# A change to a kernel

A Trainium2 kernel in raw Bass. Each change is traced through the code before it is run; then its result is given, and at the end why.

## The inputs

From the reference program:

~~~python
D_MODEL = 1024
BATCH = 1
SEQ = 256
DEPTH = 2
DEC_BATCH = 8
DEC_SEQ = 16
PAST_LEN = 128
CHUNK = 64
N_META = 16
MIX_WIDTH = D_MODEL
ATTN_WIDTH = MIX_WIDTH // 2
POOL_WIDTH = MIX_WIDTH - ATTN_WIDTH
HEAD_DIM = 64
N_HEADS = ATTN_WIDTH // (2 * HEAD_DIM)
POOL_WINDOWS = (2, 4, 8, 16)
N_POOL_GROUPS = len(POOL_WINDOWS)
POOL_GROUP_WIDTH = POOL_WIDTH // N_POOL_GROUPS
POOL_STATE = max(POOL_WINDOWS) - 1
IN_COLS = 3 * ATTN_WIDTH + POOL_WIDTH
N_EXPERTS = 16
N_EXPERT_GROUPS = 4
EXPERTS_PER_GROUP = N_EXPERTS // N_EXPERT_GROUPS
TOP_K = 2
D_EXPERT = D_MODEL // 2
Q_BLOCK = 128
ALPHA = (2 * DEPTH) ** 0.25
BETA = (8 * DEPTH) ** -0.25
LN_EPS = 1e-5
kernel_name = 'hybrid_stream_diffattn_pool_grouped_moe'
_drawn_inputs = setup_inputs
def setup_inputs(seed: int = 0) -> dict:
    key = jax.random.key(seed)
    ks = jax.random.split(key, 24)
    f32 = jnp.float32
    def nrm(k, shape, scale):
        return jax.random.normal(k, shape, f32) * scale
    v_col_scale = jnp.ones((IN_COLS,), f32).at[2 * ATTN_WIDTH:3 * ATTN_WIDTH].set(BETA)
    return {
        'x_prompt': nrm(ks[0], (BATCH, SEQ, D_MODEL), 1.0),
        'x_sample': nrm(ks[1], (DEC_BATCH, DEC_SEQ, D_MODEL), 1.0),
        'cache_k': nrm(ks[2], (DEPTH, DEC_BATCH, PAST_LEN, N_HEADS, 2 * HEAD_DIM), 1.0),
        'cache_v': nrm(ks[3], (DEPTH, DEC_BATCH, PAST_LEN, N_HEADS, 2 * HEAD_DIM), BETA),
        'state_pool': nrm(ks[4], (DEPTH, DEC_BATCH, POOL_STATE, POOL_WIDTH), 1.0),
        'meta_tokens': nrm(ks[5], (N_META, D_MODEL), 1.0),
        'ln_in_g': 1.0 + nrm(ks[6], (D_MODEL,), 0.05),
        'ln_in_b': nrm(ks[7], (D_MODEL,), 0.02),
        'w_in': nrm(ks[8], (DEPTH, D_MODEL, IN_COLS), D_MODEL ** -0.5) * v_col_scale,
        'lambda_qk': nrm(ks[9], (DEPTH, 4, HEAD_DIM), 0.1),
        'subln_w': 1.0 + nrm(ks[10], (DEPTH, 2 * HEAD_DIM), 0.05),
        'w_pool': nrm(ks[11], (DEPTH, N_POOL_GROUPS, POOL_GROUP_WIDTH, POOL_GROUP_WIDTH), POOL_GROUP_WIDTH ** -0.5),
        'pool_scale': 1.0 + nrm(ks[12], (DEPTH, POOL_WIDTH), 0.1),
        'w_out': nrm(ks[13], (DEPTH, MIX_WIDTH, D_MODEL), MIX_WIDTH ** -0.5 * BETA),
        'ln1_g': 1.0 + nrm(ks[14], (DEPTH, D_MODEL), 0.05),
        'ln1_b': nrm(ks[15], (DEPTH, D_MODEL), 0.02),
        'router_w': nrm(ks[16], (D_MODEL, N_EXPERTS), D_MODEL ** -0.5),
        'router_b': nrm(ks[17], (N_EXPERTS,), 0.01),
        'w_gate': nrm(ks[18], (DEPTH, N_EXPERTS, D_MODEL, D_EXPERT), D_MODEL ** -0.5),
        'w_up': nrm(ks[19], (DEPTH, N_EXPERTS, D_MODEL, D_EXPERT), D_MODEL ** -0.5),
        'w_down': nrm(ks[20], (DEPTH, N_EXPERTS, D_EXPERT, D_MODEL), D_EXPERT ** -0.5 * BETA),
        'ln2_g': 1.0 + nrm(ks[21], (DEPTH, D_MODEL), 0.05),
        'ln2_b': nrm(ks[22], (DEPTH, D_MODEL), 0.02),
    }
def setup_inputs(seed=0):
    import zlib
    import numpy as np
    out = dict(_drawn_inputs(seed))
    spreads = {}
    factors = {}
    for name, (base, spread) in spreads.items():
        noise = np.random.default_rng([zlib.crc32(name.encode()), seed]).standard_normal(out[name].shape)
        drawn = base * np.exp(spread * noise) if base else spread * noise
        out[name] = __import__('jax').numpy.asarray(drawn.astype(out[name].dtype))
    for name, factor in factors.items():
        out[name] = (out[name] * factor).astype(out[name].dtype)
    return out
~~~

## The kernel

This version passes the check below. Parts that the changes do not touch are left out, as marked.

~~~python
from contextlib import ExitStack
import numpy as np
import concourse.bass as bass
from concourse import mybir
F32 = mybir.dt.float32
F32R = mybir.dt.float32r
I32 = mybir.dt.int32
U32 = mybir.dt.uint32
ALU = mybir.AluOpType
ACT = mybir.ActivationFunctionType
X = mybir.AxisListType.X
DEPTH, D, NMETA, SEQ, DB, DS, PAST = 2, 1024, 16, 256, 8, 16, 128
P = 128
KT = D // P
HEADS, HD = 4, 64
AW = HEADS * 2 * HD
NTOK = NMETA + SEQ + DB * DS
WIDE = NTOK + 2
TC = [16, 144, 272, 0]
TN = [128, 128, 128, 16]
DEC = TC[2]
NE, NG, EPG = 16, 4, 4
# ... lines 23 to 29 left out
GROUP = (3, 2, 1, 0)
# ... lines 31 to 38 left out
C_ID, C_LN, C_HALF, C_EARLY = 0, 128, 128 + 16 * NORMS, 130 + 16 * NORMS
C_TRI = C_EARLY
# ... lines 41 to 43 left out
C_SUB, C_SCALE, C_RW, C_RB, C_END = (C_POOL + n for n in (64, 66, 74, 202, 218))
def columns(v):
    return v.reshape(-1, P).T
def table(inputs):
# ... lines 48 to 50 left out
    for q, (g, b) in enumerate(norms):
        c[:, C_LN + 16 * q:C_LN + 16 * q + KT] = columns(np.asarray(g))
        c[:, C_LN + 16 * q + KT:C_LN + 16 * q + 2 * KT] = columns(np.asarray(b))
    c[:, C_SUB:C_SUB + DEPTH] = np.asarray(inputs["subln_w"]).T
    scale = np.asarray(inputs["pool_scale"]).reshape(DEPTH, NG, P)[:, list(GROUP)]
    c[:, C_SCALE:C_SCALE + 4 * DEPTH] = columns(scale)
    c[:, C_RW:C_RW + KT * NE] = np.asarray(inputs["router_w"]).reshape(KT, P, NE).transpose(1, 0, 2).reshape(P, KT * NE)
# ... lines 58 to 97 left out
for _h in range(HEADS):
    CHUNKS_AT[3 * _h].append(chunk_of(U_, _h))
    CHUNKS_AT[3 * _h + 1].append(chunk_of(V_, _h))
    CHUNKS_AT[max(3 * _h - 2, -1)].append(chunk_of(Q_, _h))
    CHUNKS_AT[max(3 * _h - 1, -1)].append(chunk_of(K_, _h))
# ... lines 103 to 105 left out
def transposed_tasks(l):
    n = len(UNITS[l])
    out = [("state", 0, "act")]
    for j in range(n + 4):
        h = j // 3
        if j == n + 2 and l == 0:
            out.append(("meta_av", 12, "dve"))
        if h < HEADS:
            out += [[], [("u", h, "act")], [("v", h, "act")]][j % 3]
        if j in POOLED_AT:
            out.append(("pm", POOLED_AT[j], "act"))
        if 2 <= j < n + 2:
            out.append(("w", j - 2, "dve"))
        if 4 <= j:
            out.append(("o", j - 4, "act"))
# ... lines 121 to 127 left out
def program(nc, t, o):
    ctx = ExitStack()
    with ctx:
# ... lines 131 to 139 left out
        PS = ctx.enter_context(nc.psum_tensor("PS", [P, 8, 512], F32))
        ring = sb("ring", [P, SLOTS, CH])
        H = sb("H", [P, 4, D])
        FT = sb("FT", [P, KT, WIDE])
        QK = sb("QK", [P, 2 * HEADS * NTOK])
        CT = sb("CT", [P, C_END - 0])
        M = sb("M", [P, 7216])
        N = sb("N", [P, 4885])
# ... lines 148 to 152 left out
        stats = sb("stats", [P, 4, 16])
# ... lines 154 to 156 left out
        ident, tri, ones = (CT[:, c:c + P] for c in (C_ID, C_TRI, C_ONE))
# ... lines 158 to 199 left out
        rwg, rwb = sb("rwg", [P, KT, NE]), sb("rwb", [P, KT, NE])
        rw_sum, rw_all = sb("rw_sum", [P, 2, NE]), sb("rw_all", [P, 2, NE])
        offset, lgt, mean_rstd = sb("offset", [P, NE]), sb("lgt", [P, NE]), sb("mean_rstd", [P, 4])
        rw = CT[:, C_RW:C_RW + KT * NE].rearrange("p (k e) -> p k e", k=KT)
# ... lines 204 to 207 left out
        w_hi = [rounded(f"w_hi{i}", buf, at, SUB) for i, (buf, at) in
# ... lines 209 to 211 left out
        FThi = rounded("FThi", "ring", 5 * CH, KT * WIDE)[:, :].rearrange("p (k n) -> p k n", k=KT)
        FTlo = rounded("FTlo", "FT", 0, KT * WIDE)[:, :].rearrange("p (k n) -> p k n", k=KT)
        diag = [N[:, 1536 + 128 * i:1664 + 128 * i] for i in range(4)]
        wo_hi = [rounded(f"wo_hi{i}", "ring", s * CH, CH)[:, :].rearrange("p (k n) -> p k n", k=KT)
                 for i, s in enumerate((1, 4))]
        XOq = rounded("XOq", "QK", 0, 2 * NTOK)[:, :].rearrange("p (k n) -> p k n", k=2)
        XOhi = rounded("XOhi", "FT", 0, KT * WIDE)[:, :].rearrange("p (k n) -> p k n", k=KT)
# ... lines 219 to 234 left out
        zeros = H[64:P, 3, :]
        SUM_BANKS = [5, 2, 0, 5]
        TURN_BANKS = [(4, 7), (2, 3), (5, 6), (1, 1)]
# ... lines 238 to 243 left out
        xs = nc.dram_tensor("xs", (NTOK, D), F32, kind="Internal").ap()
        ys = [nc.dram_tensor(f"ys{l}", (2 * NTOK, D), F32, kind="Internal").ap() for l in range(DEPTH)]
# ... lines 246 to 252 left out
        dve_step, pool_step, act_step = sem("dve_step"), sem("pool_step"), sem("act_step")
        ln_var, ln_rstd, z_done, h_done = sem("ln_var"), sem("ln_rstd"), sem("z_done"), sem("h_done")
# ... lines 255 to 282 left out
        h_scaled, mean_done = sem("h_scaled"), sem("mean_done")
        zeros_set, ys_zero = sem("zeros_set"), sem("ys_zero")
        share_ps, share_in = sem("share_ps"), sem("share_in")
        end_hi, h_turned, first_kept = sem("end_hi"), sem("h_turned"), sem("first_kept")
# ... lines 287 to 297 left out
        h_gained, diag_done, bias_hi, shift_in = (
            sem("h_gained"), sem("diag_done"), sem("bias_hi"), sem("shift_in"))
# ... lines 300 to 309 left out
        def w_chunk(m):
            h, c = m // 4, m % 4
            lo = w_lo[:, h * CH:(h + 1) * CH]
            return (a.rearrange("p (k n) -> p k n", k=KT)[:, :, c * P:(c + 1) * P] for a in (ring[:, h, :], lo))
        def first_column(l, m):
            return NMETA if m % 4 == Q_ and l + 1 == DEPTH else 0
        def wp(n):
            return wp_hi[n % 4][:, :].rearrange("p (k e) -> p k e", k=KT)
# ... lines 318 to 320 left out
        def wo(half, quarter):
            k = slice(2 * quarter, 2 * quarter + 2)
            c = OUT_SLOT[half] * CH
            return (ring[:, OUT_SLOT[half], :].rearrange("p (k n) -> p k n", k=KT)[:, k, :], wo_hi[half][:, k, :],
                    w_lo[:, c:c + CH].rearrange("p (k n) -> p k n", k=KT)[:, k, :])
# ... lines 326 to 350 left out
        def ln_count(q, n):
            return sum(len(order(p)) for p in range(q)) + n + 1
# ... lines 353 to 357 left out
        LN2 = [2, 4]
        TURNED = [0, 4, 8, 8]
        DVE_TURNS = 4
        def sum_count(l, n):
            return sum(len(order(LN2[m])) for m in range(l)) + n + 1
# ... lines 363 to 366 left out
        def turn_at(n, k):
            return k % 4 * P + (k // 4 * NMETA if n == 3 else 0)
        def turn_rows(n, half, rows):
            at = turn_at(n, 4 * half)
            rows_wide = PS[:, TURN_BANKS[n][half], :].rearrange("p (k n) -> p k n", k=4)
            return rows_wide[:, :, at:at + rows]
# ... lines 373 to 377 left out
        def _(sp):
# ... lines 379 to 432 left out
            sp.dma_start(H[:, 0, :], t["x_prompt"][0, 0:P, :]).then_inc(x_in[0], 16)
            sp.dma_start(H[:, 1, :], t["x_prompt"][0, P:2 * P, :]).then_inc(x_in[1], 16)
            sp.dma_start(H[0:NMETA, 3, :], t["meta_tokens"]).then_inc(x_in[3], 16)
            sp.dma_start(H[:, 2, :], t["x_sample"].rearrange("b t n -> (b t) n")).then_inc(x_in[2], 16)
            for l in range(DEPTH):
# ... lines 438 to 449 left out
                for half, s in enumerate(OUT_SLOT):
                    sp.wait_ge(proj_ps, 16 * l + 1 + max(POS[4 * s + c] for c in range(4)))
                    load(s, t["w_out"][l, :, 512 * half:512 * half + 512].rearrange("(k p) n -> p k n", p=P))
                    if l == 0:
                        if half == 0:
                            sp.wait_ge(zeros_set, 1)
                        sp.dma_start(ys[half][0:768, :].rearrange("(a p) n -> p a n", p=64),
                                     zeros.unsqueeze(1).broadcast_to([64, 12, D])).then_inc(ys_zero, 16)
# ... lines 458 to 472 left out
                    sp.dma_start(gb_two[:, k, :], row.partition_broadcast(P)).then_inc(gb_in, 16)
            for j in tiles_of(DEPTH - 1):
                dst = o["y_prompt"][0, P * j:P * (j + 1), :] if j < 2 else o["y_sample"].rearrange("b t n -> (b t) n")
                if j < 2:
                    sp.wait_ge(h_done, ln_count(LN2[-1], j))
                    sp.dma_start(dst, H[:, j, :]).then_inc(y_out, 16)
                    continue
                for half in range(2):
                    sp.wait_ge(h_done, ln_count(LN2[-1], j) + half)
                    sp.dma_start(dst[:, 512 * half:512 * (half + 1)], H[:, j, 512 * half:512 * (half + 1)]
                                 ).then_inc(y_out, 16)
            sp.wait_ge(y_out, 64)
        @block.tensor
        def _(pe):
            def chunk(s, use):
                pe.wait_ge(landed[s], 16 * (use + 1))
            def keep_busy(count, bank, at):
                for _ in range(count):
                    pe.matmul(PS[:, bank, at:at + P], ident, ident, start=True, stop=True, skip_group_check=True)
            def turn_z(n):
                j = order(0)[n]
                pe.wait_ge(z_done, n + 1)
                if n >= 2:
                    pe.wait_ge(hx_dve, n - 1)
                    pe.wait_ge(hx_act, n - 1)
                for ks in (range(DVE_TURNS), range(DVE_TURNS, KT)):
                    for k in ks:
                        bank, at = turned_at(0, n, k)
                        mm = pe.transpose(PS[:, bank, at:at + TN[j]], Z2[n % 2][0:TN[j], k * P:(k + 1) * P],
                                          ident[0:TN[j], 0:TN[j]])
                    mm.then_inc(hx_ps, 1)
            def turn_sum(l, n):
                q = LN1[l]
                j = order(q)[n]
                pe.wait_ge(res_done, 4 * l + n + 1)
                pe.wait_ge(hx_dve, TURNED[q] + n)
                pe.wait_ge(hx_act, TURNED[q] + n)
                for ks in (range(DVE_TURNS), range(DVE_TURNS, KT)):
                    for k in ks:
                        bank, at = turned_at(q, n, k)
                        mm = pe.transpose(PS[:, bank, at:at + TN[j]], H[0:TN[j], j, k * P:(k + 1) * P],
                                          ident[0:TN[j], 0:TN[j]])
                    mm.then_inc(hx_ps, 1)
            def turn_h(l, n):
                j = order(LN2[l])[n]
                pe.wait_ge(h_gained, n + 1)
# ... lines 519 to 524 stand in the diff
                                   diag[n][0:TN[j], 0:TN[j]], start=True, stop=True)
                mm.then_inc(h_turned, 1)
            def logits(l, n):
                j, q = order(LN1[l])[n], LN1[l]
                pe.wait_ge(hx_dve, TURNED[q] + n + 1)
                pe.wait_ge(hx_act, TURNED[q] + n + 1)
                if n >= 1:
                    pe.wait_ge(ex_done, 4 * l + n)
                for k in range(KT):
                    mm = pe.matmul(PS[0:TN[j], 4, 0:NE], FT[:, k, TC[j]:TC[j] + TN[j]], rwg[:, k, :], start=(k == 0),
                                   stop=(k == KT - 1))
                mm.then_inc(lg_ps, 1)
            def rank(l, n):
                tiles = order(LN1[l])
                j = tiles[n]
                bank = rank_bank(l, n)
                pe.wait_ge(ex_done, 4 * l + n + 1)
                if n >= 1:
                    pe.wait_ge(rank_read, 4 * l + n)
                if n + 1 == len(tiles):
                    keep_busy(5, bank, 2 * P)
                pe.wait_ge(mask_done, 4 * l + n)
                for m in range(n):
                    i = tiles[m]
                    pe.matmul(PS[0:TN[j], bank, 64:64 + NE], ones[0:TN[i], 0:TN[j]], mask[0:TN[i], i, :], start=(m == 0),
                              stop=False)
                pe.wait_ge(mask_done, 4 * l + n + 1)
                pe.matmul(PS[0:TN[j], bank, 64:64 + NE], tri[0:TN[j], 0:TN[j]], mask[0:TN[j], j, :], start=(n == 0),
                          stop=True).then_inc(rank_ps, 1)
            def index_part(l, n, bank, wide):
                tiles = order(LN1[l])
                j = tiles[n]
                if wide:
                    pe.wait_ge(shared, 4 * l + n + 1)
                c = slice(0, (3 if wide else 2) * NE)
                for k in range(2):
                    mm = pe.matmul(PS[:, bank, c], hot[k][0:TN[j], j, :], vals[0:TN[j], j, k, c],
                                   start=(n == 0 and k == 0), stop=(n == len(tiles) - 1 and k == 1),
                                   skip_group_check=True)
                return mm
            def last_share(l):
                last = len(order(LN1[l])) - 1
                for n in (last - 1, last):
                    j = order(LN1[l])[n]
                    pe.wait_ge(shared, 4 * l + n + 1)
                    for k in range(2):
# ... lines 571 to 578 left out
            def term(n, a, b, c, start=False, stop=False):
                for k in range(KT):
                    mm = pe.matmul(PS[:, n % 2, c], a[:, k, :], b[:, k, c], start=(start and k == 0),
                                   stop=(stop and k == KT - 1))
                return mm
            def first_two(l):
                if l > 0:
                    pe.wait_ge(comb, 3 * l)
                    keep_busy(4, TURN_BANKS[2][0], 0)
# ... lines 588 to 633 left out
            def state_turned(l):
                bank = task_bank(l, TASK[l]["state", 0])
                pe.wait_ge(state_in, 16 * (l + 1))
                for g in range(4):
                    mm = pe.transpose(PS[:, bank, g * 120:(g + 1) * 120], spin[0:120, g * P:(g + 1) * P],
                                      ident[0:120, 0:120])
                mm.then_inc(task_ps, 1)
            def rows_turned(l, kind, h):
# ... lines 642 to 644 left out
                for y, x in enumerate((1, 2) if kind == "u" else range(4)):
                    mm = pe.transpose(PS[0:TN[x], bank, y * P:(y + 1) * P], src[:, TC[x]:TC[x] + TN[x]], ident)
# ... lines 647 to 687 left out
            def w_blocks(l, i):
# ... lines 689 to 691 left out
                if kind == "frames1" or kind == "frames0":
                    nb = 2 if kind == "frames1" else 1
                    for k in range(nb):
                        pe.transpose(PS[:, bank, k * P:(k + 1) * P], Wt[:, NMETA + k * P:NMETA + (k + 1) * P], ident)
                    mm = pe.transpose(PS[0:NMETA, bank, nb * P:(nb + 1) * P], Wt[:, 0:NMETA], ident)
                elif kind == "decode":
                    for k in range(2):
                        mm = pe.transpose(PS[:, bank, k * P:(k + 1) * P], Wt[:, k * P:(k + 1) * P], ident)
                else:
                    for g in range(HEADS):
                        mm = pe.transpose(PS[0:NMETA, bank, g * NMETA:(g + 1) * NMETA],
                                          Wt[0:NMETA, g * NMETA:(g + 1) * NMETA], ident[0:NMETA, 0:NMETA])
# ... lines 704 to 736 left out
            def o_turned(l, i):
                bank = task_bank(l, TASK[l]["o", i])
                pe.wait_ge(o_scaled, BASE[l] + i + 1)
                if UNITS[l][i][0] == "meta":
                    for g in range(HEADS):
                        mm = pe.transpose(PS[:, bank, g * NMETA:(g + 1) * NMETA], Om[:, g, :],
                                          ident[0:NMETA, 0:NMETA])
                else:
                    mm = pe.transpose(PS[:, bank, 0:P], Osb[i % 2], ident)
# ... lines 746 to 830 left out
            def first_x(l, n):
                tiles = order(LN1[l])
                j = tiles[n]
                pe.wait_ge(h_done, ln_count(LN1[l], n))
                pe.wait_ge(seat0_done, 4 * l + n + 1)
                for k in range(KT):
                    mm = pe.matmul(PS[:, 2 + k // 4, k % 4 * P:(k % 4 + 1) * P], H[0:TN[j], j, k * P:(k + 1) * P],
                                   seat0[0:TN[j], j, :], start=(n == 0 and k % 4 == 0), stop=(n + 1 == len(tiles)),
                                   skip_group_check=True)
                    if n + 1 == len(tiles) and k == KT // 2 - 1:
                        mm.then_inc(xt_half_ps, 1)
                return mm
            def keys_turned(l, heads):
                pe.wait_ge(res_done, 4 * l + len(order(LN1[l])) - 1)
                for h in heads:
# ... lines 846 to 848 left out
                    for x in range(4):
                        mm = pe.transpose(PS[0:TN[x], bank, x * P:(x + 1) * P], kT[:, h, TC[x]:TC[x] + TN[x]], ident)
# ... lines 851 to 874 left out
            def moe_round(l, rb, r, seated):
                def turn_x(i, par):
# ... lines 877 to 881 left out
                    for k in range(KT):
                        mm = pe.transpose(PS[:, 2 + k // 4, k % 4 * P:(k % 4 + 1) * P],
                                          xg[par][:, k * P:(k + 1) * P], ident)
# ... lines 885 to 916 left out
                def turn_hid(i, par, first):
# ... lines 918 to 921 left out
                    for k in range(4):
                        mm = pe.transpose(PS[:, 4, k * P:(k + 1) * P], hid[:, k * P:(k + 1) * P], ident)
# ... lines 924 to 963 left out
                def seats_turned():
                    pe.wait_ge(seat_end_done, l + 1)
                    for e in range(2):
                        for j in tiles_of(l):
                            mm = pe.transpose(PS[:, 2 + e, j * P:j * P + TN[j]], seat_end[e][0:TN[j], j, :],
                                              ident[0:TN[j], 0:TN[j]])
                    mm.then_inc(spread_ps, 1)
                def end_sum(n, e):
                    j = order(LN2[l])[n]
# ... lines 973 to 981 left out
                def end_sums():
# ... lines 983 to 990 left out
                    for n in range(2, len(order(LN2[l]))):
# ... lines 992 to 1077 left out
        def _(dve):
# ... lines 1079 to 1087 left out
            def ln_front(q, j):
                n = TN[j]
                st = stats[0:n, j, :]
                for half in range(2):
                    c = did(dve.bn_stats(st[:, 6 * half:6 * half + 6], H[0:n, j, half * 512:(half + 1) * 512]))
# ... lines 1093 to 1095 left out
            def ln_z(n):
                j = order(0)[n]
                rows = TN[j]
                st = stats[0:rows, j, :]
# ... lines 1100 to 1102 left out
                dve.tensor_scalar(Z2[n % 2][0:rows], H[0:rows, j, :], st[:, 12:13], st[:, 15:16], ALU.subtract,
                                  ALU.mult).then_inc(z_done, 1)
            def ln_h_gain(q, n, out):
# ... lines 1106 to 1108 left out
                return did(dve.scalar_tensor_tensor(out, H[0:TN[j], j, :], stats[0:TN[j], j, 12:13],
                                                    gb[0:TN[j], 0, :], ALU.subtract, ALU.mult))
            def ln_h_shift(q, n, src, gained_at):
                j = order(q)[n]
                after(gained_at)
                dve.scalar_tensor_tensor(H[0:TN[j], j, :], src, stats[0:TN[j], j, 15:16], gb[0:TN[j], 1, :], ALU.mult,
                                         ALU.add).then_inc(h_done, 1)
            def turned_h(n):
                j = order(0)[n]
                dve.wait_ge(hx_ps, 2 * n + 1)
                if n == 0:
                    dve.wait_ge(early_in, 16)
                for k in range(DVE_TURNS):
                    c = C_LN + k
                    bank, at = turned_at(0, n, k)
                    last = dve.tensor_scalar(FT[:, k, TC[j]:TC[j] + TN[j]], PS[:, bank, at:at + TN[j]],
                                             CT[:, c:c + 1], CT[:, c + KT:c + KT + 1], ALU.mult, ALU.add)
                last.then_inc(hx_dve, 1)
# ... lines 1127 to 1133 left out
            def router_gained(l):
                q = LN1[l]
                for out, c in ((rwg, C_LN + 16 * q), (rwb, C_LN + 16 * q + KT)):
                    last = did(dve.tensor_tensor(out[:, :, :], rw, CT[:, c:c + KT].unsqueeze(2).broadcast_to([P, KT, NE]),
# ... lines 1138 to 1143 left out
            def offsets(l, n):
# ... lines 1145 to 1148 left out
                then(dve.tensor_tensor(mean_rstd[p, j:j + 1], stats[p, j, 12:13], stats[p, j, 15:16], ALU.mult))
# ... lines 1150 to 1254 left out
            def choose(l, n, offset_at, placed_at, between=None):
# ... lines 1256 to 1260 left out
                then(dve.scalar_tensor_tensor(lgt[p], PS[p, 4, 0:NE], stats[p, j, 15:16], offset[p], ALU.mult,
# ... lines 1262 to 1489 left out
            def sum_added(l, n, accum_out):
                j = order(LN2[l])[n]
# ... lines 1492 to 1494 left out
                h = H[0:TN[j], j, :].rearrange("p (b n) -> p b n", b=2)
                return dve.scalar_tensor_tensor(h, PS[0:TN[j], bank:bank + 2, :], 1.0, h, ALU.mult,
                                                ALU.add, accum_out=accum_out)
            def mean_taken(l, n):
                j = order(LN2[l])[n]
                st = stats[0:TN[j], j, :]
# ... lines 1501 to 1503 left out
                dve.tensor_scalar(st[:, 13:14], st[:, 12:13], -1.0 / D, None, ALU.mult).then_inc(mean_done, 1)
            def gained_here(l, n):
                j = order(LN2[l])[n]
                p = slice(0, TN[j])
                if n == 0:
                    dve.wait_ge(gb_in, 32 * (LN2[l] + 1))
                dve.wait_ge(mean_done, sum_count(l, n))
                dve.wait_ge(ln_var, ln_count(LN2[l], n))
                dve.scalar_tensor_tensor(H[p, j, :], H[p, j, :], stats[p, j, 13:14], gb_two[p, 0, :], ALU.add,
                                         ALU.mult).then_inc(h_gained, 1)
            def bias_rest(l):
                b = C_LN + 16 * LN2[l] + KT
                dve.wait_ge(bias_hi, 1)
                dve.tensor_tensor(FTlo[:, :, NTOK:WIDE], CT[:, b:b + KT].unsqueeze(2).broadcast_to([P, KT, 2]),
                                  FThi[:, :, NTOK:WIDE].bitcast(F32), ALU.subtract).then_inc(ft_lo[l + 1], 1)
            def rows_finished(l):
                dve.wait_ge(h_turned, 4)
                dve.wait_ge(ln_rstd, ln_count(LN2[l], 3))
                for n, j in enumerate(tiles_of(l + 1)):
                    dve.scalar_tensor_tensor(H[:, j, :], H[:, j, :], stats[:, j, 15:16], gb_two[:, 1, :], ALU.mult,
                                             ALU.add).then_inc(h_done, 2 if n == 2 else 1)
            def gained(l, n):
                j = order(LN2[l])[n]
                p = slice(0, TN[j])
                if n == 0:
                    dve.wait_ge(gb_in, 32 * (LN2[l] + 1))
                dve.wait_ge(mean_done, sum_count(l, n))
                return did(dve.scalar_tensor_tensor(gained_rows[n % 2][p], H[p, j, :], stats[p, j, 13:14],
                                                    gb_two[p, 0, :], ALU.add, ALU.mult))
            def shifted(l, n, c, parts=(slice(0, D),)):
                j = order(LN2[l])[n]
                p = slice(0, TN[j])
                after(c)
                dve.wait_ge(ln_rstd, ln_count(LN2[l], n))
                for d in parts:
                    dve.scalar_tensor_tensor(H[p, j, d], gained_rows[n % 2][p, d], stats[p, j, 15:16],
                                             gb_two[p, 1, d], ALU.mult, ALU.add).then_inc(h_done, 1)
            def turned_rest(l, n):
                j = order(LN2[l])[n]
                c = slice(TC[j], TC[j] + TN[j])
                dve.wait_ge(ft_hi, 4 * (l + 1) + n + 1)
                for half, bank in enumerate(TURN_BANKS[n]):
                    k = slice(4 * half, 4 * half + 4)
                    last = dve.tensor_tensor(FTlo[:, k, c], turn_rows(n, half, TN[j]),
                                             FThi[:, k, c].bitcast(F32), ALU.subtract)
                last.then_inc(ft_lo[l + 1], 1)
            def other_rounds(l, rb, R):
                for n in range(len(tiles_of(l))):
                    sum_added(l, n, None).then_inc(sum_kept[l], 1)
                    if n == 0:
                        dve.wait_ge(sum_kept[l], 1)
                        dve.sem_inc(first_kept, 1)
                dve.wait_ge(sum_kept[l], len(tiles_of(l)))
                with dve.Fori(1, R) as r:
                    reseat(l, rb, r)
                    moe_round(l, rb, r, False)
                dve.wait_ge(rest_in[l], 32 * len(tiles_of(l)))
                dve.memset(PS[:, :, :], 0.0).then_inc(sum_kept[l], 1)
                dve.wait_ge(sum_kept[l], len(tiles_of(l)) + 1)
            def closing(l):
# ... lines 1564 to 1575 stand in the diff
                gained_here(l, 0)
                mean_taken(l, 2)
                gained_here(l, 1)
                mean_taken(l, 3)
                gained_here(l, 2)
                gained_here(l, 3)
                w_split(l + 1, 0)
                for n in range(3):
                    turned_rest(l, n)
                bias_rest(l)
                turned_rest(l, 3)
                w_split(l + 1, 1)
                w_split(l + 1, 2)
                w_split(l + 1, 3)
                rows_finished(l)
            w_read = {}
            then(dve.memset(lam[:, 6:7], EPS))
            then(dve.memset(qz[:, :, :, :, :].rearrange("p h c o t -> p (h c o t)"), 0.0))
            for n, j in enumerate(order(0)):
                dve.wait_ge(x_in[j], 16)
                ln_front(0, j)
                if n >= 1:
                    ln_z(n - 1)
                if n >= 2:
                    turned_h(n - 2)
# ... lines 1601 to 1609 stand in the diff
            dve.wait_ge(lq_in, 16)
            l4 = lq.rearrange("p l (i d) -> p l i d", i=4)
            for l in range(DEPTH):
                then(dve.tensor_tensor(l4[:, l, 0:4:2, :], l4[:, l, 0:4:2, :], l4[:, l, 1:4:2, :], ALU.mult))
                last = dve.tensor_reduce(lam[:, 2 + 2 * l:4 + 2 * l], l4[:, l, 0:4:2, :], X, ALU.add)
                last.then_inc(lam_sum, 1)
            for n in range(4):
                h = H[0:TN[order(0)[n]], order(0)[n], :]
                ln_h_shift(0, n, h, ln_h_gain(0, n, h))
                if n == 1:
                    w_split(0, 3)
            dve.wait_ge(consts_in, 16)
            dve.wait_ge(lam_exp, 1)
            for l in range(DEPTH):
                then(dve.tensor_tensor(lam[:, l:l + 1], lam[:, 3 + 2 * l:4 + 2 * l], lam[:, 2 + 2 * l:3 + 2 * l],
                                       ALU.subtract))
                then(dve.tensor_scalar(lam[:, l:l + 1], lam[:, l:l + 1], -LAM_INIT[l], None, ALU.add))
                then(dve.tensor_scalar(cols[:, l:l + 1], CT[:, C_SUB + l:C_SUB + l + 1], 1.0 - LAM_INIT[l], None,
                                       ALU.mult))
            rb = 0
            for l in range(DEPTH):
                dve.memset(WTz, 0.0)
                qz_filled(l, 0)
                w_split(l, 4)
                units = len(UNITS[l])
                for j in range(16):
                    if j % 3 == 2 and j < 9:
                        qz_filled(l, j // 3 + 1)
                    if 4 <= j:
                        o_scale(l, j - 4)
                    for m in CHUNKS_AT.get(j, ()):
                        if POS[m] + 3 < 16:
                            w_split(l, POS[m] + 3)
                    for half, part in WO_AT.get(j, ()):
                        wo_split(l, half, part)
                    if j < units:
                        front(l, j)
                    if 2 <= j < units + 2:
                        w_copied(l, j - 2)
                    if 1 <= j <= units:
                        back(l, j - 1)
                    if j == 4:
                        router_gained(l)
                q = LN1[l]
                tiles = order(q)
                for n, j in enumerate(tiles):
# ... lines 1656 to 1658 left out
                    st = stats[0:rows, j, :]
                    last = n + 1 == len(tiles)
                    c = did(dve.scalar_tensor_tensor(H[0:rows, j, :], H[0:rows, j, :], ALPHA,
# ... lines 1662 to 1665 left out
                    if last:
                        dve.tensor_scalar(st[:, 12:13], st[:, 13:14], 1.0 / D, None, ALU.mult).then_inc(last_mean, 1)
# ... lines 1668 to 1679 left out
                    dve.wait_ge(ln_rstd, ln_count(q, n))
# ... lines 1681 to 1705 left out
        def _(act):
# ... lines 1707 to 1709 left out
            def load_ck(l, h):
                if h > 0:
                    act.wait_ge(score_ps, BASE[l] + 3 * h)
                elif l > 0:
                    act.wait_ge(h_gained, 4)
                act.dma_start(M[:, 0:1024], t["cache_k"][l, h]).then_inc(ck_in, 16)
            def load_cv(l, h):
                if h > 0:
                    act.wait_ge(cv_used, HEADS * l + h)
                elif l > 0:
                    act.wait_ge(h_done, ln_count(LN2[l - 1], 3))
                act.dma_start(M[:, 1024:2048], t["cache_v"][l, h]).then_inc(cv_in, 16)
            def turned_sum(q, n):
                j = order(q)[n]
                act.wait_ge(hx_ps, 2 * (TURNED[q] + n) + 2)
                bank, _ = turned_at(q, n, DVE_TURNS)
                act.activation(FT[:, DVE_TURNS:KT, TC[j]:TC[j] + TN[j]],
                               PS[:, bank, :].rearrange("p (k n) -> p k n", k=KT - DVE_TURNS)[:, :, 0:TN[j]], ACT.Copy
                               ).then_inc(hx_act, 1)
            def turned_h(n):
                j = order(0)[n]
                act.wait_ge(hx_ps, 2 * n + 2)
                for k in range(DVE_TURNS, KT):
                    c = C_LN + k
                    bank, at = turned_at(0, n, k)
                    last = act.activation(FT[:, k, TC[j]:TC[j] + TN[j]], PS[:, bank, at:at + TN[j]],
                                          ACT.Identity, bias=CT[:, c + KT:c + KT + 1], scale=CT[:, c:c + 1])
                last.then_inc(hx_act, 1)
            def ft_split(q, n):
                j = order(q)[n]
                c = slice(TC[j], TC[j] + TN[j])
                act.wait_ge(hx_dve, TURNED[q] + n + 1)
                act.wait_ge(hx_act, TURNED[q] + n + 1)
                act.activation(FThi[:, :, c], FT[:, :, c], ACT.Copy).then_inc(ft_hi, 1)
            def w_split(l, rb, n):
                m = CHUNK_ORDER[n]
                h = m // 4
                if all(POS[4 * h + c] >= n for c in range(4)):
                    act.wait_ge(landed[h], 16 * (dense_use(h, l, rb) + 1))
                if n >= 4:
                    act.wait_ge(proj_ps, 16 * l + n - 3)
                act.activation(wp(n), list(w_chunk(m))[0], ACT.Copy).then_inc(wp_hi_done, 1)
            def squared_rows(l, n):
                j = order(LN2[l])[n]
                p = slice(0, TN[j])
                act.wait_ge(mean_done, sum_count(l, n))
                if n >= 1:
                    act.wait_ge(ln_var, ln_count(LN2[l], n - 1))
                act.activation(square_rows[p], H[p, j, :], ACT.Square, bias=stats[p, j, 13:14], accum_out=stats[p, j, 14:15]).then_inc(ln_var, 1)
            def squared_last(l, j):
                p = slice(0, TN[j])
                act.wait_ge(last_mean, l + 1)
                act.activation(square_rows[p], H[p, j, :], ACT.Square, scale=-1.0, bias=stats[p, j, 12:13],
                               accum_out=stats[p, j, 14:15]).then_inc(ln_var, 1)
            def diagonal(l, n):
# ... lines 1765 to 1770 stand in the diff
                b = C_LN + 16 * LN2[l] + KT
                act.activation(FThi[:, :, NTOK:WIDE], CT[:, b:b + KT].unsqueeze(2).broadcast_to([P, KT, 2]), ACT.Copy
                               ).then_inc(bias_hi, 1)
            def turned_hi(l, n):
                j = order(LN2[l])[n]
                c = slice(TC[j], TC[j] + TN[j])
                act.wait_ge(h_turned, 4 * l + n + 1)
                for half, bank in enumerate(TURN_BANKS[n]):
                    k = slice(4 * half, 4 * half + 4)
                    last = act.activation(FThi[:, k, c], turn_rows(n, half, TN[j]),
                                          ACT.Copy)
                last.then_inc(ft_hi, 1)
            def proj(l, m):
                h, c, n = m // 4, m % 4, POS[m]
                act.wait_ge(proj_ps, 16 * l + n + 1)
                if c == V_ and h > 0:
                    act.wait_ge(task_ps, TASK_BASE[l] + TASK[l]["v", h - 1] + 1)
                dst = {Q_: qT[:, h, :], K_: kT[:, h, :], V_: vT, U_: D4[:, h, :]}[c]
                at = slice(first_column(l, m), NTOK)
                if l > 0:
                    act.activation(shift_cols[:, n:n + 1], PS[:, n % 2, NTOK:NTOK + 1], ACT.Copy).then_inc(shift_in, 1)
                    act.wait_ge(shift_in, n + 1)
                    act.activation(dst[:, at], PS[:, n % 2, at], ACT.Identity,
                                   bias=shift_cols[:, n:n + 1]).then_inc(proj_sb, 1)
                else:
                    act.activation(dst[:, at], PS[:, n % 2, at], ACT.Copy).then_inc(proj_sb, 1)
            def task(l, kind, n):
                i = TASK[l][kind, n]
                act.wait_ge(task_ps, TASK_BASE[l] + i + 1)
                return 4 + i % 2, emptied(l, i)[1]
            def state_kept(l):
                bank, _ = task(l, "state", 0)
                act.activation(stT, PS[:, bank, 0:480].rearrange("p (g n) -> p g n", g=4),
                               ACT.Copy).then_inc(task_act, 1)
            def k_rows(l, heads):
                for h in heads:
                    c = slice(h * P, (h + 1) * P)
                    bank = key_bank(l)
                    act.wait_ge(k_turned, HEADS * l + h + 1)
                    act.activation(kout[:, 0:3, c], PS[:, bank, 0:384].rearrange("p (t e) -> p t e", t=3), ACT.Copy)
                    act.activation(kmeta[:, c], PS[0:NMETA, bank, 384:512], ACT.Copy).then_inc(k_kept, 1)
            def k_stored(l):
                act.wait_ge(k_kept, HEADS * (l + 1))
                act.dma_start(o["new_k_prompt"][l, 0, NMETA:].rearrange("(t p) h e -> p t (h e)", p=P),
                              kout[:, 0:2, :]).then_inc(k_out, 16)
# ... lines 1816 to 1819 left out
            def v_rows(l, h):
                bank, done = task(l, "v", h)
                dst = V[:, :, h * P:(h + 1) * P]
                act.activation(dst[:, 0:3, :], PS[:, bank, 0:384].rearrange("p (t e) -> p t e", t=3), ACT.Copy)
                act.activation(dst[0:NMETA, 3, :], PS[0:NMETA, bank, 384:512], ACT.Copy).then_inc(task_act, 1)
# ... lines 1825 to 1832 left out
            def u_rows(l, g):
# ... lines 1834 to 1836 left out
                else:
                    act.wait_ge(h_done, ln_count(LN2[l - 1], 3) if l else ln_count(0, 3))
                act.activation(uout, PS[:, bank, 0:256].rearrange("p (t e) -> p t e", t=2),
                               ACT.Copy).then_inc(task_act, 1)
# ... lines 1841 to 1845 left out
            def pooled(l, g):
                bank, _ = task(l, "pm", g)
                if g == 1:
                    act.activation(rw_all[:, :, :].rearrange("p k e -> p (k e)"), PS[:, bank, NTOK:NTOK + 2 * NE],
                                   ACT.Copy).then_inc(rw_in, 1)
                act.activation(D4[:, g, :], PS[:, bank, 0:NTOK], ACT.Copy,
                               scale=CT[:, C_SCALE + 4 * l + g:C_SCALE + 4 * l + g + 1]).then_inc(task_act, 1)
            def exps(l, i):
# ... lines 1854 to 1856 left out
                if kind == "meta":
                    xm = x[0:NMETA].rearrange("p m n -> p (m n)")[:, 0:128]
                    act.activation(xm, xm, ACT.Exp, scale=SCALE).then_inc(exp_done, 1)
# ... lines 1860 to 1862 left out
                for m in range(2):
                    last = act.activation(x[:, m, 0:n], x[:, m, 0:n], ACT.Exp, bias=sm[:, 2 + m:3 + m], scale=SCALE,
                                          accum_out=sm[:, 4 + m:5 + m])
                last.then_inc(exp_done, 1)
            def squared(l, i):
                if UNITS[l][i][0] == "meta":
                    bank, _ = task(l, "meta_av", i)
                    for g in range(HEADS):
                        last = act.activation(N[0:NMETA, P * g:P * g + P], PS[0:NMETA, bank, g * P:(g + 1) * P], ACT.Square,
                                              scale=P ** -0.5, accum_out=ssq[0:NMETA, 12 + g:13 + g])
                else:
# ... lines 1874 to 1876 left out
                    last = act.activation(squares, PS[:, 6 + i % 2, 0:P], ACT.Square, scale=P ** -0.5,
                                          accum_out=ssq[:, i:i + 1])
                last.then_inc(sq_done, 1)
            def mixed(l, i):
                kind, h = UNITS[l][i]
                bank, _ = task(l, "o", i)
                if kind == "meta":
                    last = act.activation(OT[:, :, 0:NMETA], PS[:, bank, 0:64].rearrange("p (h q) -> p h q", h=HEADS),
                                          ACT.Copy, scale=cols[:, l:l + 1])
                else:
                    c = {"frames0": TC[0], "frames1": TC[1], "decode": DEC}[kind]
                    last = act.activation(OT[:, h, c:c + P], PS[:, bank, 0:P], ACT.Copy, scale=cols[:, l:l + 1])
                last.then_inc(task_act, 1)
            def wo_split(l, rb, half, quarter):
# ... lines 1891 to 1898 left out
                act.activation(hi, w, ACT.Copy).then_inc(wo_hi_done, 1)
            def xo_split(l, what, task):
                x, hi, _ = xo(what)
                act.wait_ge(task_act, emptied(l, TASK[l][task])[1])
                act.activation(hi, x, ACT.Copy).then_inc(xo_hi, 1)
            def moe_round(l, rb, r, seated):
                E0 = 16 * (rb + r)
                def turned(i, par):
                    E = E0 + 2 * i + par
                    act.wait_ge(xt_ps, E + 1)
                    act.activation(x_hi[par][:, :].rearrange("p (b n) -> p b n", b=2), PS[:, 2:4, :], ACT.Copy
                                   ).then_inc(xt_hi, 1)
                def turned_half(half):
# ... lines 1912 to 1916 left out
                    act.activation(x_hi[0][:, c], PS[:, 2 + half, :], ACT.Copy
                                   ).then_inc(xt_half_hi if half == 0 else xt_hi, 1)
                def split_up(i, par, n, js):
                    E = E0 + 2 * i + par
                    for j in js:
# ... lines 1922 to 1929 left out
                        act.activation(w_hi[j][:, :], quarter(3 * par + n, j)[0], ACT.Copy).then_inc(up_hi, 1)
                def split_down(i, par, js, last=False):
                    E = E0 + 2 * i + par
                    for j in js:
# ... lines 1934 to 1940 left out
                        act.activation(w_hi[j][:, :], quarter(5 if par == 0 else 2, j)[0], ACT.Copy).then_inc(down_hi, 1)
# ... lines 1942 to 1945 left out
                def hid_turned(i, par, hi=h_hi):
                    E = E0 + 2 * i + par
                    act.wait_ge(ht_ps, E + 1)
                    act.activation(hi[:, :], PS[:, 4, :], ACT.Copy).then_inc(ht_hi, 1)
                def result(i, par, bank=5):
# ... lines 1951 to 1956 left out
                    act.activation(ob[par].rearrange("p (b n) -> p b n", b=2), PS[:, bank:bank + 2, :], ACT.Copy,
                                   scale=seat_gate[:, bass.ds(2 * i + par, 1)]).then_inc(o_sb, 1)
                def first_rounded():
                    act.wait_ge(down_used, 4 * (E0 + NE - 2) + 4)
                    act.activation(ob_hi[0][:, :].rearrange("p (b n) -> p b n", b=2), PS[:, 5:7, :], ACT.Copy,
                                   scale=seat_gate[:, NE - 2:NE - 1]).then_inc(end_hi, 1)
                def last_rounded(half):
                    c = slice(512 * half, 512 * half + 512)
                    act.wait_ge(half_end, 2 * l + 1 + half)
                    act.activation(ob_hi[1][:, c], PS[:, half, :], ACT.Copy, scale=seat_gate[:, NE - 1:NE]
# ... lines 1967 to 2013 left out
                if seated:
                    n = NTOK if l == 0 else P * len(tiles_of(l))
                    act.wait_ge(spread_ps, l + 1)
                    act.activation(spread[:, :, 0:n], PS[:, 2:4, 0:n], ACT.Copy).then_inc(spread_sb, 1)
# ... lines 2018 to 2061 left out
            turned_h(0)
            turned_h(1)
# ... lines 2064 to 2066 left out
            turned_h(2)
            ft_split(0, 2)
            w_split(0, rb, 1)
            turned_h(3)
# ... lines 2071 to 2172 left out
        def _(pool):
# ... lines 2174 to 2179 left out
            def ln_power(q, n):
                p = slice(0, TN[order(q)[n]])
                j = order(q)[n]
                pool.wait_ge(ln_var, ln_count(q, n))
                if q in LN1 and n + 1 == len(order(q)):
                    then(pool.tensor_scalar(stats[p, j, 14:15], stats[p, j, 14:15], 1.0 / D, EPS, ALU.mult, ALU.add))
                pool.tensor_tensor(stats[p, j, 15:16], stats[p, j, 14:15], half[p, 0:1], ALU.pow
                                   ).then_inc(ln_rstd, 1)
            def h_prepared(l):
                for j in tiles_of(l):
                    h = H[0:TN[j], j, :]
                    last = pool.tensor_scalar(h, h, ALPHA, 0.0, ALU.mult, ALU.add)
                last.then_inc(h_scaled, 1)
            def row_power(l, n):
                j = order(LN2[l])[n]
                st = stats[0:TN[j], j, :]
                pool.wait_ge(ln_var, ln_count(LN2[l], n))
                then(pool.tensor_scalar(st[:, 14:15], st[:, 14:15], 1.0 / D, EPS, ALU.mult, ALU.add))
                pool.tensor_tensor(st[:, 15:16], st[:, 14:15], half[0:TN[j], 0:1], ALU.pow).then_inc(ln_rstd, 1)
            def results_added(l):
                pool.wait_ge(h_scaled, l + 1)
                for k in range(2):
                    for j in order(LN2[l]):
                        if k == 1:
                            pool.wait_ge(y_in[j], 32 * l + 16)
                        pool.dma_start(H[0:TN[j], j, :], result_rows(l, k, j), accum_op=ALU.add).then_inc(y_in[j], 16)
            def rest_added(l):
                for k in range(2):
                    for j in tiles_of(l):
                        pool.dma_start(H[0:TN[j], j, :], result_rows(l, k, j), accum_op=ALU.add).then_inc(rest_in[l], 16)
# ... lines 2210 to 2271 left out
            def rows_out(l, n):
                j = order(LN1[l])[n]
                pool.wait_ge(h_done, ln_count(LN1[l], n))
                pool.dma_start(xs[P * j:P * j + TN[j], :], H[0:TN[j], j, :]).then_inc(xs_out, 16)
# ... lines 2276 to 2316 left out
            for l in range(DEPTH):
# ... lines 2318 to 2369 left out
                with pool.Else():
                    for j in tiles_of(l):
                        pool.wait_ge(y_in[j], 32 * (l + 1))
                    pool.dma_start(ys[l][0:768, :].rearrange("(a p) n -> p a n", p=64),
                                   zeros.unsqueeze(1).broadcast_to([64, 12, D])).then_inc(ys_again[l], 16)
# ... lines 2375 to 2384 left out
_OUTS = [("y_prompt", (1, SEQ, D)), ("y_sample", (DB, DS, D)),
# ... lines 2386 to 2389 left out
def layout(inputs):
    w, ck, cv = (np.asarray(inputs[n]) for n in ("w_in", "cache_k", "cache_v"))
    w4 = w.reshape(DEPTH, D, 4, HEADS, P).transpose(0, 1, 3, 2, 4).copy()
    w4[:, :, :, U_] = w4[:, :, list(GROUP), U_].copy()
    wo = np.asarray(inputs["w_out"]).copy()
    wo[:, AW:] = wo[:, AW:].reshape(DEPTH, NG, P, D)[:, list(GROUP)].reshape(DEPTH, AW, D)
    paired = {}
    for name in ("w_gate", "w_up"):
        e = np.asarray(inputs[name])
        paired[name] = np.ascontiguousarray(e.reshape(DEPTH, NE, KT // 2, 2, P, DE).transpose(0, 1, 2, 4, 3, 5)
# ... lines 2400 to 2424 left out
~~~

## The check

Each version is built for the chip and then run in the instruction-level simulator with its race detector on. The run must end, and the outputs must be finite and agree with the reference within bounds. A version can fail by a data race, a semaphore race, a deadlock, NaN or inf, wrong values, a read of memory that it has not written, or a refusal by the build. The simulator fills memory that was never written with NaN and refuses most reads of bytes that still belong to an earlier tile. The race detector takes semaphore waits and drains, with what follows from them, as order. Queue order serves between TensorE's matmuls and transposes, except in the row-tile case below; on another engine it does not order a compute instruction's write after an earlier compute instruction's read, whatever the distance. It also counts as data races, when nothing orders them, two engines on one PSUM bank and 32-partition quadrant, reads included; two matmuls from different row tiles of one tiling mode into one bank and quadrant; and two Pool instructions in which different Q7 cores both read or both write the same 16 partitions, the cores being counted from each operand's start partition. A wait on an engine's compute instruction covers its earlier compute instructions. Most reads of SBUF or PSUM bytes last written under another tensor's name are refused, padding included.

## Change 1, to the kernel above

~~~diff
--- before.py
+++ after.py
@@ -519,6 +519,13 @@
                 pe.wait_ge(diag_done, n + 1)
                 if n == 2:
                     pe.wait_ge(comb, 3 * (l + 1))
+                if TN[j] < P:
+                    for k in range(KT):
+                        at = turn_at(n, k)
+                        mm = pe.transpose(PS[:, TURN_BANKS[n][k // 4], at:at + TN[j]], H[0:TN[j], j, k * P:(k + 1) * P],
+                                          ident[0:TN[j], 0:TN[j]])
+                    mm.then_inc(h_turned, 1)
+                    return
                 for k in range(KT):
                     at = turn_at(n, k)
                     mm = pe.matmul(PS[:, TURN_BANKS[n][k // 4], at:at + TN[j]], H[0:TN[j], j, k * P:(k + 1) * P],
@@ -1564,12 +1571,13 @@
                 if l + 1 == DEPTH:
                     mean_taken(l, 0)
                     mean_taken(l, 1)
-                    gain_at = gained(l, 0)
+                    gain_at = [gained(l, 0), gained(l, 1)]
                     mean_taken(l, 2)
-                    for n in range(2):
-                        shifted(l, n, gain_at)
-                        gain_at = gained(l, n + 1)
-                    shifted(l, 2, gain_at, (slice(0, 512), slice(512, D)))
+                    shifted(l, 0, gain_at[0])
+                    shifted(l, 1, gain_at[1])
+                    dve.wait_ge(h_done, ln_count(LN2[l], 0))
+                    gain_at.append(gained(l, 2))
+                    shifted(l, 2, gain_at[2], (slice(0, 512), slice(512, D)))
                     return
                 mean_taken(l, 0)
                 mean_taken(l, 1)
@@ -1601,9 +1609,9 @@
             ln_z(3)
             turned_h(2)
             w_split(0, 0)
+            turned_h(3)
             for n in range(3):
                 ft_rest(0, n)
-            turned_h(3)
             w_split(0, 1)
             ft_rest(0, 3)
             w_split(0, 2)
@@ -1765,6 +1773,10 @@
                 j = order(LN2[l])[n]
                 p = slice(0, TN[j])
                 act.wait_ge(ln_rstd, ln_count(LN2[l], n))
+                if TN[j] < P:
+                    act.wait_ge(h_gained, n + 1)
+                    act.activation(H[p, j, :], H[p, j, :], ACT.Copy, scale=stats[p, j, 15:16]).then_inc(diag_done, 1)
+                    return
                 act.activation(diag[n][p, 0:TN[j]], ident[p, 0:TN[j]], ACT.Copy, scale=stats[p, j, 15:16]
                                ).then_inc(diag_done, 1)
             def bias_rounded(l):
~~~

### Trace

1. The hunks in order.
 - `turn_h`: for a tile with `TN[j] < P`, eight PE transposes of `H[0:TN[j], j, ...]` into `TURN_BANKS[n]`, then `h_turned` +1. They replace the matmuls against `diag[n]`.
 - `closing`, last layer: `gained(l, 1)` moves ahead of `mean_taken(l, 2)` and `shifted(l, 0)`; `shifted` takes its own step counts; a wait on `h_done` stands before `gained(l, 2)`. Buffers: `gained_rows[0..1]`, H.
 - DVE start: `turned_h(3)` moves ahead of `ft_rest(0, 0..2)`. Buffers: FT and the turn banks; semaphores `hx_ps`, `hx_dve`.
 - `diagonal`: for the short tile, a wait on `h_gained`, an in-place ACT scale of H by rstd, and `diag_done` +1, with no write of `diag[n]`.

2. Which n is the short tile? `TN = [128, 128, 128, 16]`, so j = 3. `turn_at` adds `k // 4 * NMETA` only for n == 3, and `TURN_BANKS[3] = (1, 1)`, so the meta tile is n = 3 of `order(LN2[0])`. Columns are k = 0 → 0..15, k = 3 → 384..399, k = 4 → 16..31, k = 7 → 400..415. All eight are disjoint in bank 1, so no transpose overwrites another. Each output is [128, 16] fp32 from a [16, 128] input with `ident[0:16, 0:16]`. That is the form of `turn_z` for a 16-row tile. Dtypes of H, `ident` and PS are all F32, and PE writes only PSUM, so the operands are legal.

3. Does clearing of has_written bits matter inside bank 1? The Trainium skill's PSUM page says that `first_mm` clears bits and not data, and nothing accumulates here, so earlier columns stay intact. The contraction is 16 rows from partition 0, as the replaced matmul had, so the row position does not change either.

4. Is the arithmetic the same? The old product was H^T times diag(rstd), that is H[r, c]·rstd[r] placed at [c, r]. The new path first forms H[r, c]·rstd[r] on ACT with `scale=stats[p, j, 15:16]`, a [P, 1] operand per partition, and then transposes. Element values agree up to rounding. The shift is not in either path: `bias_rounded` and `bias_rest` put it in the two extra columns, and `proj` adds `shift_cols`. The values hold.

5. Ordering of the in-place write of `H[0:16, 3, :]`. The writer before it is DVE `gained_here(l, 3)`, whose `.then_inc(h_gained, 1)` is the fourth one; `closing` takes that branch only for l = 0, so the count is exactly 4. ACT waits `h_gained` >= n + 1 = 4. The rstd comes from `row_power`, covered by `act.wait_ge(ln_rstd, ln_count(LN2[l], n))`. An earlier reader is ACT `squared_rows(l, 3)`; DVE itself waits `ln_var` at `ln_count(LN2[l], 3)` before gaining, so that read is over. The reader afterwards is PE, through `pe.wait_ge(diag_done, n + 1)` = 4. ACT gives the four increments in its own order. No pair is left open.

6. Does anything later expect unscaled `H[0:16, 3, :]`? `rows_finished` touches `H[:, j, :]` for `tiles_of(l + 1)`; it addresses all 128 rows and gives 2 to `h_done` at n == 2, so that list is three full tiles and covers the missing meta tile by count. Had j = 3 been in it, the scale would be applied twice; the extra increment at n == 2 makes 1 + 1 + 2 = 4, so it is not. The final store handles j < 2 and the sample tile. `zeros = H[64:P, 3, :]` covers other partitions. The scaled rows are not reused in a printed line.

7. Can the new ACT wait close a cycle? `gained_here(l, 3)` needs `mean_done` from DVE's `mean_taken(l, 3)` and `ln_var` from `squared_rows(l, 3)`. `diagonal(l, 3)` already waited for `ln_rstd` at n = 3, which needs that same `ln_var`, so on ACT the square must already precede it. Between `mean_taken(l, 3)` and `gained_here(l, 3)`, DVE runs `gained_here(l, 2)`, which waits only for earlier counts. PE's `turn_h(3)` already waited `h_gained` 4, so PE's sums lie ahead of it. DVE's `turned_rest` and `rows_finished`, which depend on ACT, come after the gain. No cycle forms.

8. `diag[3]` is no longer written. Its printed reader is the matmul loop, which `return` skips for the short tile. No unwritten read follows.

9. Last layer, first trip: `mean_taken` 0 and 1, then `gained(l, 0)` into `gained_rows[0]` and `gained(l, 1)` into `gained_rows[1]`. Each waits `mean_done` at `sum_count(l, n)`, already issued. `H[.., j, :]` is read beside ACT's square read; these two SBUF reads, on DVE and ACT, do not conflict.

10. Does the earlier write to `gained_rows[1]` strike `square_rows`? Their placements are left out. In the old order `gained(l, 1)` waited behind `ln_rstd` for n = 0 only, while `squared_rows(l, 1)` and `(l, 2)` write the same `square_rows` with nothing printed ordering them after the gain's reader. An overlap would already have raced, so that particular alias is ruled out. Some other resident of those bytes, freed only by the first rstd, cannot be tested: the defining line is left out. `gained_rows[0]` had no such cover.

11. Shifts: `shifted(l, 0, gain_at[0])` waits for its own gain and `ln_rstd` 0, then writes H; `shifted(l, 1, gain_at[1])` likewise. ACT's square read of H is finished by `ln_rstd`. The write to H[1] comes after `gained(l, 1)` completes, so the gain's read of H is closed too.

12. Reuse: `gained(l, 2)` writes `gained_rows[0]`, last read by `shifted(l, 0)`. Queue order would not serve. Counts: q = 0 to 3 add 4 + 4 + 4 + 3 = 15, so `ln_count(LN2[1], 0)` = 16. Actual `h_done` increments are 4, 4, 1 + 1 + 2 and 3, then `shifted(l, 0)` makes 16. The wait therefore means precisely that read has finished. `shifted(l, 1)` is issued before the wait and increments to 17; DVE completes in FIFO order, so no increment can stand in for another. `gain_at[2]` is the appended value, and the two half increments make 18 and 19 for SP.

13. Start of the kernel: `turned_h(3)` waits `hx_ps` 7, from PE `turn_z(3)`, which needs `z_done` 4 and `hx_dve`, `hx_act` >= 2. `ln_z(3)` is ahead of it, as are `turned_h(0)` and `(1)`. Could PE hold `turn_z(3)` behind work that needs `ft_rest`? The PE call order is left out; no wait printed in `turn_z` names `ft_lo`. ACT reaches its own `turned_h(3)` after `ft_split(0, 2)` and `w_split(0, 1)`, neither with a printed wait on DVE's `ft_rest`.

14. FTlo shares FT's bytes at offset 0. `turned_h(3)` writes the columns of `order(0)[3]` alone; `ft_rest(0, 0..2)` takes other tiles' columns, by the per-tile `ft_split` slices. `ft_rest(0, 3)` still follows. `hx_dve` is raised by DVE in the same sequence 3, 4, so `ft_split(0, 3)` is served no earlier than the data. No overlap arises.

15. The riskiest new access is the in-place scaling of `H[0:16, 3, :]`, closed by `act.wait_ge(h_gained, n + 1)` and `pe.wait_ge(diag_done, n + 1)`. The reuse of `gained_rows[0]` is closed by the `h_done` wait at 16. What remains is the unseen placement of `gained_rows[1]` and the unseen PE order at the start. No fault follows from the printed lines, so the forecast is a pass.

Verdict before the run: it passes the check (chance of passing: 86 in 100).

### Result

The version passed the check.

## Why change 1 passed

A near version failed with a data race:

~~~text
RaceCondition: Single-core race (core 0)
WRITE(N) without proper synchronization with prior op READ(N) which is DVE instruction #1185, but this WRITE is only synchronized with DVE instructions through #1184.
Prior Instruction I-12641 : DVE TensorScalarPtr wait:S[ln_rstd]>=16 out=[dt.float32@H_set:[[4096, 128], [1, 1024]]] in=[dt.float32@N_set+2816:[[4885, 128], [1, 1024]], dt.float32@stats_set+15:[[64, 128], [1, 1]], dt.float32@M_set+1024:[[7216, 128], [1, 1024]]] op0=AluOpType.mult reverse0=False op1=AluOpType.add reverse1=False apply_transpose=False is_tensor_scalar_addr=False is_scalar_tensor_tensor=True is_tensor_tensor_scan=False negate_second_output=False  update:S[h_done]++1
[cut]
~~~

From that version to this one:

~~~diff
--- before.py
+++ after.py
@@ -1575,6 +1575,7 @@
                     mean_taken(l, 2)
                     shifted(l, 0, gain_at[0])
+                    shifted(l, 1, gain_at[1])
+                    dve.wait_ge(h_done, ln_count(LN2[l], 0))
                     gain_at.append(gained(l, 2))
-                    shifted(l, 1, gain_at[1])
                     shifted(l, 2, gain_at[2], (slice(0, 512), slice(512, D)))
                     return
~~~

The place where it could most easily have broken is the second use of `gained_rows[0]` in the last layer. `gained(l, 0)` fills it, `shifted(l, 0, gain_at[0])` reads it, and `gained(l, 2)` writes it again, since `gained_rows[n % 2]` gives slot 0 for n = 0 and n = 2. Both are DVE compute instructions, and by the check's rule queue order outside TensorE does not order a compute instruction's write after an earlier compute instruction's read.

The line that keeps it right is `dve.wait_ge(h_done, ln_count(LN2[l], 0))`. `shifted(l, 0)` raises `h_done` when it completes, and the wait stands before the new write. The count is 4 + 4 + 4 + 3 + 1 = 16.

The near version lacks that wait and issues `shifted(l, 1)` after `gained(l, 2)`. Its message names the prior read: DVE #1185, a TensorScalarPtr with `wait:S[ln_rstd]>=16`, reading `N_set+2816` and writing `H_set` from offset 0 with a row step of 4096 (tile 0), `S[h_done]++1`. `ln_rstd` 16 is the count of n = 0, so this is `shifted(l, 0)`. The write is ordered only through #1184. The message cuts off the writer; it is very likely `gained(l, 2)`.

On a chip. No chip run of this version is shown, and a pass in the simulator leaves that open.

The trace in hindsight. Step 12 decided it: the reuse of `gained_rows[0]`, "Queue order would not serve", and the wait at 16. The recount gives 4, 4, 4, 3 for the four norms, and 16, 17, 18, 19 in the last.

Step 10 left the placement of `gained_rows[1]` open, and step 13 the PE order at the start; both rested on left-out lines, and the pass settles them for the simulator. Step 6 inferred the members of `tiles_of(l + 1)` from the increment of 2 at n == 2, the list's body not being printed.

To carry over. When a reordering on the vector engine lets a two-slot buffer be refilled, find the semaphore wait on the last reader's completion before the refill, and compute its count; by this check, queue order does not order that write after the read.
